# A change to a kernel

A Trainium2 kernel in Tile for eight cores. Each change is traced through the code before it is run; then its result is given, and at the end why.

## The inputs

From the reference program:

~~~python
D_MODEL = 1024
BATCH = 1
SEQ = 512
DEPTH = 2
N_GROUPS = 4
MIX_WIDTH = D_MODEL
GROUP_WIDTH = MIX_WIDTH // N_GROUPS
HEAD_DIM = 64
GROUP_HEADS = GROUP_WIDTH // HEAD_DIM
Q_BLOCK = 128
MLA_Q_LORA = 192
MLA_KV_LORA = 128
MLA_NOPE_DIM = 64
MLA_ROPE_DIM = 32
MLA_V_DIM = HEAD_DIM
ROPE_THETA = 10000.0
IDX_HEADS = 4
IDX_DIM = 32
DSA_TOPK = 256
NSA_KV_DIM = HEAD_DIM
CMP_LEN = 32
CMP_STRIDE = 16
SEL_LEN = 64
SEL_TOPN = 16
WINDOW = 512
EPS = 1e-6
NEG_INF = -1e30
kernel_name = "hymba_mla_fox_dsa_nsa_adaln"
PROJ_WIDTH = sum(w for _, w in SEGMENTS)
_drawn_inputs = setup_float32
def setup_float32(seed: int = 0) -> dict:
    key = jax.random.key(0)
    ks = jax.random.split(key, 20)
    f32 = jnp.float32
    nrm = lambda k, shape, s: jax.random.normal(k, shape, f32) * s
    D = D_MODEL
    return {
        "x": nrm(ks[0], (BATCH, SEQ, D), 1.0),
        "c": nrm(ks[1], (BATCH, D), 1.0),
        "rms_g": 1.0 + nrm(ks[2], (DEPTH, D), 0.05),
        "w_ada": nrm(ks[3], (DEPTH, D, 3 * D), 0.5 * D ** -0.5),
        "b_ada": nrm(ks[4], (DEPTH, 3 * D), 0.01),
        "w_in": nrm(ks[5], (DEPTH, D, PROJ_WIDTH), D ** -0.5),
        "mla_q_norm": 1.0 + nrm(ks[6], (DEPTH, MLA_Q_LORA), 0.05),
        "mla_w_uq": nrm(ks[7], (DEPTH, MLA_Q_LORA, GROUP_HEADS * (MLA_NOPE_DIM + MLA_ROPE_DIM)), MLA_Q_LORA ** -0.5),
        "mla_kv_norm": 1.0 + nrm(ks[8], (DEPTH, MLA_KV_LORA), 0.05),
        "mla_w_ukv": nrm(ks[9], (DEPTH, MLA_KV_LORA, GROUP_HEADS * (MLA_NOPE_DIM + MLA_V_DIM)), MLA_KV_LORA ** -0.5),
        "fox_b_f": 3.0 + nrm(ks[10], (DEPTH, GROUP_HEADS), 0.5),
        "nsa_cmp_pos": nrm(ks[11], (DEPTH, 2, CMP_LEN, NSA_KV_DIM), 0.1),
        "nsa_cmp_w1": nrm(ks[12], (DEPTH, 2, CMP_LEN * NSA_KV_DIM, NSA_KV_DIM), (CMP_LEN * NSA_KV_DIM) ** -0.5),
        "nsa_cmp_w2": nrm(ks[13], (DEPTH, 2, NSA_KV_DIM, NSA_KV_DIM), NSA_KV_DIM ** -0.5),
        "out_norm_g": 1.0 + nrm(ks[14], (DEPTH, MIX_WIDTH), 0.05),
        "w_out": nrm(ks[15], (DEPTH, MIX_WIDTH, D), MIX_WIDTH ** -0.5),
        "final_g": 1.0 + nrm(ks[16], (D,), 0.05),
    }
def setup_float32(seed=0):
    import zlib
    import numpy as np
    out = dict(_drawn_inputs(seed))
    spreads = {}
    factors = {'b_ada': 2.789,
     'mla_q_norm': 8.0,
     'mla_kv_norm': 5.253,
     'fox_b_f': 11.797,
     'nsa_cmp_pos': 4.664,
     'out_norm_g': 3.214}
    for name, (base, spread) in spreads.items():
        noise = np.random.default_rng([zlib.crc32(name.encode()), seed]).standard_normal(out[name].shape)
        drawn = base * np.exp(spread * noise) if base else spread * noise
        out[name] = __import__('jax').numpy.asarray(drawn.astype(out[name].dtype))
    for name, factor in factors.items():
        out[name] = (out[name] * factor).astype(out[name].dtype)
    return out
def setup_inputs():
    return {k: jnp.asarray(v).astype(jnp.bfloat16) for k, v in setup_float32(0).items()}
~~~

## The kernel

This version passes the check below. Parts that the changes do not touch are left out, as marked.

~~~python
import numpy as np
import concourse.bass as bass
from concourse import mybir
BF = mybir.dt.bfloat16
F32 = mybir.dt.float32
AF = mybir.ActivationFunctionType
ALU = mybir.AluOpType
AX = mybir.AxisListType.X
NEG = -1.0e30
EPS = 1e-6
R8 = [list(range(8))]
C_QLAT, C_LAT, C_KR = 0, 192, 320
C_FQ, C_FK, C_FV, C_FF = 352, 608, 864, 1120
C_DQ, C_DK, C_DV = 1124, 1380, 1636
# ... lines 15 to 17 left out
CHUNKS = [(1892, 2312), (0, 352), (2312, 2708), (608, 1124), (1380, 1892), (352, 608), (1124, 1380), (2708, 3732)]
# ... lines 19 to 21 left out
def _tables():
# ... lines 23 to 25 left out
    cb = np.zeros((128, 704), np.float32)
    cb[:, 0:128] = np.eye(128)
    lf = np.zeros((128, 2, 128), np.float32)
# ... lines 29 to 50 left out
    pcl = np.zeros((8, 4, 512), np.float32)
# ... lines 52 to 71 left out
def kernel(tc, ins, outs):
    nc = tc.nc
    cb_t, pcb_t, pcf_t, pcl_t = _tables()
    cb_d = nc.inline_tensor(cb_t, name="tab_cb")
    pcb_d = nc.inline_tensor(pcb_t, name="tab_pcb")
    pcf_d = nc.inline_tensor(pcf_t, name="tab_pcf")
    pcl_d = nc.inline_tensor(pcl_t, name="tab_pcl")
# ... lines 79 to 85 left out
class _K:
    def __init__(self, tc, nc, ins, outs, cp, wp, sb, pS, pT, pO, pM):
        self.tc, self.nc, self.ins, self.outs = tc, nc, ins, outs
        self.cp, self.wp, self.sb = cp, wp, sb
        self.pS, self.pT, self.pO, self.pM = pS, pT, pO, pM
    def S(self, shape=None, dt=F32):
        return self.pS.tile(shape or [128, 512], dt, name="psS", tag="S")
    def T(self, shape, dt=BF):
        return self.pT.tile(shape, dt, name="psT", tag="T")
    def O(self, shape, dt=F32):
        return self.pO.tile(shape, dt, name="psO", tag="O")
# ... lines 97 to 120 stand in the diff
        d["uq1"] = wp.tile([128, 384], BF, name=f"uq1_{l}")
        d["uq2"] = wp.tile([64, 384], BF, name=f"uq2_{l}")
        d["ukv"] = wp.tile([128, 512], BF, name=f"ukv_{l}")
        nc.sync.dma_start(d["uq1"][:], ins["mla_w_uq"][l, 0:128, :])
        nc.sync.dma_start(d["uq2"][:], ins["mla_w_uq"][l, 128:192, :])
        nc.sync.dma_start(d["ukv"][:], ins["mla_w_ukv"][l])
        d["c1"] = wp.tile([128, 2, 16, 64], BF, name=f"c1_{l}", tag="c1")
        d["c2"] = wp.tile([64, 2, 64], BF, name=f"c2_{l}")
        d["cpos"] = wp.tile([16, 2, 128], BF, name=f"cpos_{l}")
        return d
    def load_cmp_w(self, l):
        nc, ins, d = self.nc, self.ins, self.SW[l]
        nc.sync.dma_start(d["cpos"][:], ins["nsa_cmp_pos"][l].rearrange("a (j t) d -> j a (t d)", t=2))
        nc.sync.dma_start(d["c2"][:], ins["nsa_cmp_w2"][l].rearrange("a k n -> k a n"))
        for a in range(2):
            nc.sync.dma_start(d["c1"][:, a], ins["nsa_cmp_w1"][l, a].rearrange("(j p) n -> p j n", p=128))
# ... lines 137 to 154 stand in the diff
        nc.scalar.dma_start(vr[50:52, :], ins["mla_q_norm"][:, 0:128])
        nc.scalar.dma_start(vr[52:54, 0:64], ins["mla_q_norm"][:, 128:192])
# ... lines 157 to 190 stand in the diff
        self.pairid = cb[:, 640:704]
        self.augr_nsa, self.pcf, self.pcl = augr_nsa, pcf, pcl
        pair = cp.tile([128, 128], F32, name="pair")
        nc.vector.tensor_copy(pair[:, 0:64], self.pairid)
        nc.vector.tensor_copy(pair[:, 64:128], self.pairid)
# ... lines 196 to 203 stand in the diff
            g["idx"] = cp.tile([96, 8, 64], BF, name=f"g_idx{l}")
            g["augm"] = cp.tile([128, 512], BF, name=f"g_augm{l}")
            g["lf"] = cp.tile([4, 8, 64], F32, name=f"g_lf{l}")
            g["k1"] = cp.tile([128, 3, 8, 64], BF, name=f"g_k1{l}")
            g["cmp"] = cp.tile([128, 2, 8, 32], BF, name=f"g_cmp{l}")
            g["k2"] = cp.tile([128, 4, 8, 64], BF, name=f"g_k2{l}")
            g["v1"] = cp.tile([128, 8, 260], BF, name=f"g_v1{l}")
            g["v2"] = cp.tile([128, 8, 260], BF, name=f"g_v2{l}")
            g["mod"] = cp.tile([128, 8, 3], F32, name=f"g_mod{l}")
            nc.gpsimd.tensor_copy(g["augm"][0:64], augr_nsa[0:64, 0:512])
            G.append(g)
        self.G = G
# ... lines 216 to 221 left out
        self.qblk = cp.tile([128, 4, 128], BF, name="qblk")
        nc.gpsimd.memset(self.qblk[:], 0.0)
        self.augl_mla = cp.tile([128, 2, 128], BF, name="augl_mla")
        nc.gpsimd.tensor_copy(self.augl_mla[0:64], self.aug_al[0:64])
        self.augr_fox = cp.tile([100, 512], BF, name="augr_fox")
        nc.gpsimd.memset(self.augr_fox[:], 0.0)
        nc.gpsimd.tensor_copy(self.augr_fox[0:64], augr_nsa[0:64, 0:512])
        self.augr_dsa = cp.tile([66, 512], BF, name="augr_dsa")
        nc.gpsimd.tensor_copy(self.augr_dsa[64:66], augr_nsa[64:66, 0:512])
        self.vp = []
# ... lines 232 to 246 left out
        nc.vector.tensor_scalar(t2[:], t2[:], 1.0, None, ALU.add)
        nc.vector.reciprocal(t2[:], t2[:])
        nc.vector.tensor_tensor(t2[:], t1[:], t2[:], ALU.mult)
        sc = cp.tile([128, 8, 2], BF, name="sc")
        nc.vector.tensor_copy(sc[:, :, 0], t2[:])
        nc.vector.tensor_tensor(sc[:, :, 1], t2[:], sc[:, :, 0], ALU.subtract)
        x = cp.tile([128, 512], F32, name="x0")
        nc.vector.tensor_copy(x[:], xb[:])
# ... lines 255 to 267 stand in the diff
            self.bcast(yall[:], y[:], "R p f -> S p R f")
        for h in range(2):
            nc.sync.dma_start(self.outs[0][0, :, h * 512:(h + 1) * 512].rearrange("(r t) c -> t r c", r=8),
                              yall[h * 64:(h + 1) * 64])
    def bcast(self, dst, src, pat, acq=None):
        s = self.sems.pop(0)
        inc = self.cc.remote_dma_broadcast_einops(dst, src, remote_sem=s, repeat=pat)
        self.cc.wait_inc(s, inc, acquire=[dst if acq is None else acq])
    def mod(self, l, wada, sc):
        nc, sb = self.nc, self.sb
        ps = self.M([128, 3, 2])
        for b in range(3):
            for k in range(8):
                nc.tensor.matmul(ps[:, b], wada[:, k, b * 128:(b + 1) * 128], sc[:, k], start=(k == 0), stop=(k == 7))
        m = self.cp.tile([128, 3], F32, name=f"mod{l}")
        nc.vector.tensor_tensor(m[:], ps[:, :, 0], self.vt[:, 40 + 3 * l:43 + 3 * l], ALU.add)
        nc.vector.tensor_tensor(m[:], ps[:, :, 1], m[:], ALU.add)
        self.bcast(self.G[l]["mod"][:], m[:], "R p c -> S p R c")
    def mod_post(self, l):
        nc = self.nc
        mt = self.G[l]["mod"][:].rearrange("p r c -> p (r c)")
        a = self.cp.tile([128, 8], F32, name=f"moda{l}")
        nc.vector.scalar_tensor_tensor(a[:], mt[:, 8:16], 1.0, self.vt[:, 8 * l:8 * l + 8], ALU.add, ALU.mult)
        return a, mt[:, 0:8], mt[:, 16:24]
# ... lines 292 to 299 left out
        g = self.cp.tile([128, 512], F32, name=f"gate{l}", tag="gate")
        nc.scalar.copy(g[:], ps[:])
        return g
    def prep(self, l):
        nc, sb, d, vt = self.nc, self.sb, self.SW[l], self.vt
# ... lines 305 to 315 left out
        wc1 = self.wp.tile([128, 2, 512], BF, name=f"wc1_{l}")
        wc2 = self.wp.tile([64, 2, 512], BF, name=f"wc2_{l}")
# ... lines 318 to 322 left out
        ps = self.S()
        for h in range(4):
            nc.tensor.matmul(ps[0:64, h * 128:(h + 1) * 128], uqT[:, h, 128:192], ukT[:, h, :], start=True, stop=True)
        nc.scalar.copy(wc2[:, 0], ps[0:64])
        nc.vector.tensor_tensor(wc2[:, 1], ps[0:64], wc2[:, 0], ALU.subtract)
        wr1 = self.wp.tile([128, 4, 32], BF, name=f"wr1_{l}")
        wr2 = self.wp.tile([64, 4, 32], BF, name=f"wr2_{l}")
        for wr, uq in ((wr1, d["uq1"]), (wr2, d["uq2"])):
# ... lines 331 to 340 stand in the diff
        pT = sb.tile([128, 2, 16], BF, name="cposT", tag="cposT")
        nc.scalar.copy(pT[:], pp[:])
        ps = self.M([64, 2])
        for a in range(2):
            for j in range(16):
# ... lines 346 to 352 stand in the diff
        ss = sb.tile([128, 1], F32, name="ss", tag="ss")
        nc.scalar.activation(junk[:], x[:], AF.Square, accum_out=ss[:])
        ps = self.M([128, 1])
        nc.tensor.matmul(ps[:], self.pair[:], ss[:], start=True, stop=True)
        r = sb.tile([128, 1], F32, name="rr", tag="rr")
        nc.vector.tensor_scalar(r[:], ps[:], 1.0 / n, EPS, ALU.mult, ALU.add)
        nc.scalar.activation(r[:], r[:], AF.Ln)
        nc.scalar.activation(r[:], r[:], AF.Exp, scale=-0.5)
# ... lines 361 to 363 left out
    def projT(self, l, out, c0, n, w=None, hi=False, cut=None):
        w = self.w(l, c0, n) if w is None else w
        hs = self.hp(hi)
        for k in range(8):
            for i, h in enumerate(hs):
                self.nc.tensor.matmul(out, w[:, k, :], h[:, k, :] if cut is None else h[:].rearrange("p k (i t) -> p k t i", t=2)[:, k, cut, :],
                                      start=(k == 0 and i == 0), stop=(k == 7 and i == len(hs) - 1))
    def projTM(self, l, out, segs, hi=False):
        hs = self.hp(hi)
        for k in range(8):
            for i, h in enumerate(hs):
# ... lines 375 to 399 stand in the diff
        nc.vector.tensor_tensor(hL[:], hF[:], hT[:], ALU.subtract)
        self.hT, self.hL = hT, hL
        ps = self.M([32, 64])
        self.projT(l, ps[:], C_IK, 32, hi=True)
        ip = sb.tile([96, 64], BF, name="ip", tag="ip")
        nc.scalar.copy(ip[0:32], ps[:])
        nc.scalar.copy(ip[64:96], ps[:])
        nc.vector.tensor_tensor(ip[32:64], ps[:], ip[0:32], ALU.subtract)
# ... lines 408 to 411 left out
        iq = sb.tile([96, 256], BF, name="iq", tag="iq")
# ... lines 413 to 421 left out
        nc.vector.tensor_scalar(wcol[64:128], pgv[64:128, :, 1], 0.5, None, ALU.mult)
        gl = sb.tile([128, 6], F32, name="gl", tag="gl")
        nc.vector.tensor_scalar(gl[:], pg[:, 4:10], -40.0, None, ALU.max)
        wpm = sb.tile([128, 2, 64], F32, name="wpm", tag="wpm")
        for t in range(2):
            nc.vector.tensor_scalar(wpm[:, t, :], self.pairid, wcol[:, t:t + 1], None, ALU.mult)
        nc.scalar.activation(gl[:], gl[:], AF.Exp, scale=-1.0)
        nc.gpsimd.tensor_scalar(gl[:], gl[:], 1.0, None, ALU.add)
# ... lines 430 to 435 stand in the diff
            for i, h in enumerate(hs):
                nc.tensor.matmul(ps[0:64, 0:320], h[:, k, :], self.w(l, C_QLAT, 320)[:, k, :],
                                 start=(k == 0 and i == 0), stop=(k == 7 and i == len(hs) - 1))
        st = sb.tile([64, 2], F32, name="st", tag="st")
        jk = sb.tile([64, 192], F32, name="jk", tag="jk")
        nc.scalar.activation(jk[:, 0:128], ps[0:64, 192:320], AF.Square, accum_out=st[:, 1:2])
        nc.scalar.activation(jk[:], ps[0:64, 0:192], AF.Square, accum_out=st[:, 0:1])
        nc.vector.tensor_scalar(st[:, 0:1], st[:, 0:1], 1.0 / 192, EPS, ALU.mult, ALU.add)
# ... lines 444 to 449 left out
        pt = self.T([128, 3, 64], F32)
# ... lines 451 to 468 left out
        pv = self.S([128, 256])
# ... lines 470 to 476 left out
        pk = self.S([128, 2, 64])
# ... lines 478 to 489 left out
        self.projT(l, pr[64:96, 0, :], C_KR, 32, hi=P)
        self.projT(l, pr[64:96, 1, :], 0, 0, w=d["wkr"][:], hi=P)
        cos, sin = self.pcf[64:96, 0:64], self.pcf[64:96, 64:128]
        kt = sb.tile([96, 2, 64], F32, name="kt", tag="kt")
        nc.vector.tensor_tensor(kt[64:96, 0], pr[64:96, 0], cos, ALU.mult)
        nc.vector.tensor_tensor(kt[64:96, 1], pr[64:96, 1], sin, ALU.mult)
        kpe = sb.tile([128, 64], BF, name="kpe", tag="kpe")
        nc.vector.tensor_tensor(kt[64:96, 0], kt[64:96, 0], kt[64:96, 1], ALU.add)
# ... lines 498 to 536 stand in the diff
                self.projT(l, pq[t * 64:(t + 1) * 64, h, :], C_NQ + 64 * h, 64, hi=P)
        nq = sb.tile([128, 2, 128], BF, name="nq", tag="nq")
        nc.scalar.mul(nq[:].rearrange("p a b -> p (a b)"), pq[:].rearrange("p a b -> p (a b)"), 0.125)
        pq = self.S([128, 4, 64])
        combos = ((0, 0), (0, 1), (1, 0))
        for h in range(4):
            for i, (a_, b_) in enumerate(combos):
                hc = slice(h * 128, (h + 1) * 128)
                nc.tensor.matmul(pq[:, h, :], d["wc1"][:, a_, hc], ql1[:, b_], start=(i == 0), stop=False)
                nc.tensor.matmul(pq[:, h, :], d["wc2"][:, a_, hc], ql2[:, b_], start=False, stop=(i == 2))
        qm = sb.tile([128, 2, 256], BF, name="qm", tag="qm")
# ... lines 548 to 553 left out
        for i, (w1, w2) in enumerate(((u1, u2), (d["wr1"], d["wr2"]))):
# ... lines 555 to 558 left out
        qt = sb.tile([96, 2, 4, 64], F32, name="qt", tag="qt")
        nc.vector.tensor_tensor(qt[64:96, 0], pr[64:96, 0], cos.unsqueeze(1).broadcast_to([32, 4, 64]), ALU.mult)
        nc.vector.tensor_tensor(qt[64:96, 1], pr[64:96, 1], sin.unsqueeze(1).broadcast_to([32, 4, 64]), ALU.mult)
# ... lines 562 to 567 stand in the diff
                zc = self.w(l, C_Z, 1024)[:, k, :].rearrange("p (m c) -> p m c", m=4)[:, :, h * 128:(h + 1) * 128]
                nc.tensor.matmul(pz[h * 64:(h + 1) * 64, :], hT[:, k, :], zc, start=(k == 0), stop=(k == 7))
        zs = sb.tile([128, 512], F32, name="zs", tag="qt")
        nc.vector.tensor_scalar(zs[:], pz[:], -40.0, None, ALU.max)
        ze = sb.tile([128, 512], F32, name="ze", tag="ze")
        nc.scalar.activation(ze[:], zs[:], AF.Exp, scale=-1.0)
        nc.scalar.activation(ze[:], ze[:], AF.Ln, bias=1.0)
# ... lines 575 to 608 stand in the diff
        nc.vector.tensor_scalar(r4[:], ps[:], 1.0 / 256, EPS, ALU.mult, ALU.add)
        nc.scalar.activation(r4[:], r4[:], AF.Ln)
        nc.scalar.activation(r4[:], r4[:], AF.Exp, scale=-0.5)
        szv = sz[:].rearrange("p (m c) -> p m c", m=4)
        odt, idn = (F32, self.identf[:]) if P else (BF, self.ident)
        og = sb.tile([128, 4, 128], odt, name="og", tag="hF")
        pt = self.T([128, 4, 2, 64], odt)
# ... lines 616 to 631 left out
        po = self.S()
        for i, o in enumerate(oTs):
# ... lines 634 to 636 left out
                                     start=(k == 0 and i == 0), stop=(k == 7 and i == len(oTs) - 1))
        t = sb.tile([128, 512], F32, name="resid", tag="junk")
# ... lines 639 to 645 stand in the diff
            s = self.S()
            n = len(mms[t])
            for i, (lt, rh) in enumerate(mms[t]):
                nc.tensor.matmul(s[:], lt, rh, start=(i == 0), stop=(i == n - 1))
            nm = sb.tile([128, 1], F32, name="nm", tag="nm", bufs=4)
            nc.vector.tensor_reduce(nm[:], s[:], AX, ALU.max, negate=True)
# ... lines 652 to 664 stand in the diff
                for t in range(2):
                    sl = slice(t * 64, (t + 1) * 64)
                    v = vseg(hh) * 65
# ... lines 668 to 673 stand in the diff
        for t in range(2):
            sl = slice(t * 64, (t + 1) * 64)
# ... lines 676 to 682 stand in the diff
        for t in range(2):
# ... lines 684 to 695 stand in the diff
            pairs = G["cmp"][:, a].rearrange("p r c -> p (r c)")
            for j in range(16):
                nc.tensor.matmul(ps[:, a, :], d["c1"][:, a, j, :], pairs[:, j:j + 8 * 30 + 1:8], start=(j == 0), stop=(j == 15))
        hx = sb.tile([64, 2, 31], F32, name="hx", tag="hx")
        for a in range(2):
            nc.vector.tensor_scalar(hx[:, a], ps[:, a], d["cbias"][:, a:a + 1], -40.0, ALU.add, ALU.max)
        he = sb.tile([64, 2, 31], F32, name="he", tag="he")
        nc.scalar.activation(he[:], hx[:], AF.Exp, scale=-1.0)
        nc.scalar.activation(he[:], he[:], AF.Ln, bias=1.0)
# ... lines 705 to 710 stand in the diff
        kc = sb.tile([64, 31], BF, name="kc", tag="kc")
        nc.scalar.copy(kc[:], ps[:, 0, 0:31])
        nc.vector.tensor_copy(self.vc[:, 0:64], ps[0:31, 1, :])
        s = self.S([128, 2, 32])
        for t in range(2):
            nc.tensor.matmul(s[:, t, 0:31], nq[0:64, t, :], kc[:], start=True, stop=False)
            nc.tensor.matmul(s[:, t, 0:31], self.aug_al[0:66, t, :], self.augr_nsa[:, 512:543], start=False, stop=True)
        nm = sb.tile([128, 2], F32, name="nmc", tag="nmc")
        nc.vector.tensor_reduce(nm[:], s[:, :, 0:31], AX, ALU.max, negate=True)
# ... lines 720 to 725 stand in the diff
        ptS = sb.tile([31, 2, 128], BF, name="ptc", tag="ptc")
        nc.vector.tensor_copy(ptS[:], pt[:])
        O = [self.O([128, 2, 65]), self.O([128, 2, 65])]
# ... lines 729 to 735 stand in the diff
        nc.gpsimd.tensor_tensor(lm[:], G["lf"][:].rearrange("p r c -> p (r c)"), self.pcl[:], ALU.mult)
        cs = sb.tile([4, 512], F32, name="cs", tag="ze")
        nc.vector.tensor_tensor_scan(cs[:], lm[:], lm[:], 0.0, ALU.add, ALU.bypass)
        nc.gpsimd.tensor_scalar(lm[:], cs[:], -1.0, cs[:, 511:512], ALU.mult, ALU.add)
        hi = sb.tile([4, 512], BF, name="hi", tag="hi")
        nc.gpsimd.tensor_copy(hi[:], lm[:])
        nc.gpsimd.tensor_copy(self.augr_fox[64:68], hi[:])
        nc.gpsimd.tensor_tensor(self.augr_fox[96:100], lm[:], hi[:], ALU.subtract)
    def topk_scores(self, l, iq, wpm):
        nc, sb, G = self.nc, self.sb, self.G[l]
        rel = []
        for t in range(2):
            s = self.S()
            nc.tensor.matmul(s[:], iq[:, t * 128:(t + 1) * 128], G["idx"][:].rearrange("p r c -> p (r c)"), start=True, stop=True)
            rl = sb.tile([128, 512], F32, name="rl", tag="rl", bufs=2)
            nc.scalar.activation(rl[:], s[:], AF.Relu)
            rel.append(rl)
        s = self.S([128, 256])
        for t in range(3):
            for h in range(2):
                ks = slice(h * 256, (h + 1) * 256)
                if t < 2:
                    nc.tensor.matmul(s[h * 64:(h + 1) * 64, :], wpm[:, t, :], rel[t][:, ks], start=(t == 0), stop=False)
                else:
                    nc.tensor.matmul(s[h * 64:(h + 1) * 64, :], self.ident[0:64, 0:64], self.augr_nsa[0:64, ks], start=False, stop=True)
        sc = sb.tile([128, 256], F32, name="sc_i", tag="sc_i")
        nc.scalar.copy(sc[:], s[:])
        wk = sb.tile([128, 256], F32, name="wk", tag="wk")
# ... lines 764 to 775 stand in the diff
        bx = sb.tile([64, 129], F32, name="bx", tag="bx")
        nc.vector.tensor_copy(bx[:], top[64:128, :])
        by = sb.tile([64, 129], F32, name="by", tag="by")
        nc.vector.tensor_tensor(by[:], top[0:64, :], bx[:, ::-1], ALU.min)
# ... lines 780 to 801 left out
~~~

## The check

Each version is built for the chip and then run in the instruction-level simulator with its race detector on. The run must end, and the outputs must be finite and agree with the reference within bounds. A version can fail by a data race, a semaphore race, a deadlock, NaN or inf, wrong values, a read of memory that it has not written, or a refusal by the build. The simulator fills memory that was never written with NaN and refuses most reads of bytes that still belong to an earlier tile. Tile gives a tile its slot at its first write; tiles of one tag take their slots in the order in which the code first writes them, while other ready work may be reordered; a deadlock over slots is found when the kernel is built.

## Change 1, to the kernel above

~~~diff
--- before.py
+++ after.py
@@ -97,24 +97,31 @@
     def M(self, shape, dt=F32):
         return self.pM.tile(shape, dt, name="psM", tag="M")
     def w(self, l, c0, n):
-        for (a, b), t in zip(CHUNKS, self.W[l]):
+        for i, (a, b) in enumerate(CHUNKS):
             if a <= c0 and c0 + n <= b:
-                return t[:, :, c0 - a:c0 - a + n]
+                return self.W[l][i][:, :, c0 - a:c0 - a + n]
         raise AssertionError((c0, n))
-    def load_w(self, l):
+    def gate(self, t):
+        n = self.ngate
+        self.ngate += 1
+        if t.dtype == F32:
+            self.nc.sync.dma_start(self.gate_t[0:1, n:n + 1], t)
+        else:
+            self.nc.sync.dma_start(self.gate_b[0:1, n:n + 1], t)
+    def load_w(self, l, which):
         nc = self.nc
-        Wl = []
-        for i, (a, b) in enumerate(CHUNKS):
+        Wl = self.W.setdefault(l, {})
+        for i in which:
+            a, b = CHUNKS[i]
             n = b - a
             t = self.wp.tile([128, 8, n], BF, name=f"w{i}_{l}", tag="wzo" if i == 7 else f"w{i}", bufs=2 if i == 0 else 1)
             src = self.ins["w_in"][l, :, a:b].rearrange("(k p) n -> p k n", p=128)
             if n > 600:
-                nc.sync.dma_start(t[:, 0:4, :], src[:, 0:4, :])
-                nc.sync.dma_start(t[:, 4:8, :], src[:, 4:8, :])
+                for q in range(4):
+                    nc.sync.dma_start(t[:, 2 * q:2 * q + 2, :], src[:, 2 * q:2 * q + 2, :])
             else:
                 nc.sync.dma_start(t[:], src)
-            Wl.append(t)
-        self.W[l] = Wl
+            Wl[i] = t
     def load_small_w(self, l):
         nc, wp, ins = self.nc, self.wp, self.ins
         d = {}
@@ -137,18 +144,20 @@
     def load_wout(self, l):
         t = self.wp.tile([128, 8, 1024], BF, name=f"wout_{l}", tag="wzo")
         src = self.ins["w_out"][l].rearrange("(k p) n -> p k n", p=128)
-        self.nc.sync.dma_start(t[:, 0:4], src[:, 0:4])
-        self.nc.sync.dma_start(t[:, 4:8], src[:, 4:8])
+        for q in range(4):
+            self.nc.sync.dma_start(t[:, 2 * q:2 * q + 2], src[:, 2 * q:2 * q + 2])
         self.WO[l] = t
     def run(self, cb_d, pcb_d, pcf_d, pcl_d):
         nc, tc, ins, cp, wp, sb = self.nc, self.tc, self.ins, self.cp, self.wp, self.sb
         self.W, self.WO, self.SW = {}, {}, {}
+        wada = [wp.tile([128, 8, 384], BF, name=f"wada{l}", tag="wada") for l in range(2)]
+        nc.sync.dma_start(wada[0][:], ins["w_ada"][0].rearrange("(k p) n -> p k n", p=128))
         vr = cp.tile([64, 128], BF, name="vr")
         nc.gpsimd.memset(vr[:], 0.0)
+        cb = cp.tile([128, 704], BF, name="cb")
         nc.scalar.dma_start(vr[32:40, :], ins["c"][0].rearrange("(k p) -> k p", p=128))
+        nc.scalar.dma_start(cb[:], cb_d[:, :])
         nc.scalar.dma_start(vr[40:46, :], ins["b_ada"].rearrange("l (b p) -> (l b) p", p=128))
-        cb = cp.tile([128, 704], BF, name="cb")
-        nc.scalar.dma_start(cb[:], cb_d[:, :])
         nc.scalar.dma_start(vr[0:16, :], ins["rms_g"].rearrange("l (k p) -> (l k) p", p=128))
         nc.scalar.dma_start(vr[16:32, :], ins["out_norm_g"].rearrange("l (k p) -> (l k) p", p=128))
         nc.scalar.dma_start(vr[48:50, :], ins["mla_kv_norm"][:, :])
@@ -157,34 +166,17 @@
         xb = sb.tile([128, 512], BF, name="xb")
         for h in range(2):
             nc.sync.dma_start(xb[h * 64:(h + 1) * 64, :], ins["x"][0, :, h * 512:(h + 1) * 512])
-        wada = []
-        for l in range(2):
-            t = wp.tile([128, 8, 384], BF, name=f"wada{l}", tag="wada")
-            wada.append(t)
-        nc.sync.dma_start(wada[0][:], ins["w_ada"][0].rearrange("(k p) n -> p k n", p=128))
         pid = nc.sync.partition_id()
         augr_nsa = cp.tile([66, 544], BF, name="augr_nsa")
         nc.sync.dma_start(augr_nsa[:], pcb_d[bass.ds(pid * 66, 66), :])
         pcf = cp.tile([128, 129], F32, name="pcf")
         nc.sync.dma_start(pcf[:], pcf_d[bass.ds(pid * 128, 128), :])
         pcl = cp.tile([4, 512], F32, name="pcl")
-        nc.sync.dma_start(pcl[:], pcl_d[bass.ds(pid * 4, 4), :])
         fbT = cp.tile([4, 2], BF, name="fbT")
-        with nc.allow_non_contiguous_dma(reason="eight elements"):
-            nc.sync.dma_start(fbT[:], ins["fox_b_f"].rearrange("l h -> h l"))
         self.SW[0] = self.load_small_w(0)
-        self.load_w(0)
-        self.load_cmp_w(0)
-        nc.sync.dma_start(wada[1][:], ins["w_ada"][1].rearrange("(k p) n -> p k n", p=128))
-        self.load_wout(0)
-        fgb = cp.tile([128, 512], BF, name="fgb")
-        self.SW[1] = self.load_small_w(1)
-        self.load_w(1)
-        self.load_cmp_w(1)
-        self.load_wout(1)
-        for h in range(2):
-            nc.sync.dma_start(fgb[h * 64:(h + 1) * 64, :],
-                              ins["final_g"][h * 512:(h + 1) * 512].unsqueeze(0).broadcast_to([64, 512]))
+        self.gate_t = cp.tile([1, 64], F32, name="gate_t")
+        self.ngate = 0
+        self.load_w(0, [0, 1])
         self.ident = cb[:, 0:128]
         self.aug_fox = cb[:, 128:384].rearrange("p (t c) -> p t c", t=2)
         self.aug_al = cb[:, 384:640].rearrange("p (t c) -> p t c", t=2)
@@ -196,8 +188,7 @@
         self.pair = pair
         self.identf = cp.tile([128, 128], F32, name="identf")
         nc.vector.tensor_copy(self.identf[:], self.ident)
-        self.fbT = cp.tile([4, 2], F32, name="fbTf")
-        nc.gpsimd.tensor_copy(self.fbT[:], fbT[:])
+        self.gate_b = cp.tile([1, 64], BF, name="gate_b")
         G = []
         for l in range(2):
             g = {}
@@ -255,13 +246,44 @@
         with tc.collective(replica_groups=R8, shared_outs=shared, sems=2 * 9 + 1) as cc:
             self.cc = cc
             self.sems = list(cc.sems)
-            for l in range(2):
-                self.mod(l, wada[l], sc)
-                if l == 0:
-                    self.prep(0)
-                    x = self.layer(0, x)
-                else:
-                    x = self.layer(1, x)
+            self.mod(0, wada[0], sc)
+            self.prep(0)
+            self.gate(self.G[0]["mod"][0:1, 7, 2:3])
+            self.load_w(0, [2])
+            nc.sync.dma_start(pcl[:], pcl_d[bass.ds(pid * 4, 4), :])
+            with nc.allow_non_contiguous_dma(reason="eight elements"):
+                nc.sync.dma_start(fbT[:], ins["fox_b_f"].rearrange("l h -> h l"))
+            self.fbT = cp.tile([4, 2], F32, name="fbTf")
+            nc.gpsimd.tensor_copy(self.fbT[:], fbT[:])
+            self.gate(self.W[0][1][0:1, 7, 351:352])
+            self.load_w(0, [3])
+            self.gate(self.W[0][2][0:1, 7, 395:396])
+            self.load_w(0, [4])
+            self.gate(self.W[0][3][0:1, 7, 515:516])
+            self.load_w(0, [5, 6])
+            self.gate(self.W[0][4][0:1, 7, 511:512])
+            self.load_cmp_w(0)
+            self.SW[1] = self.load_small_w(1)
+            self.gate(self.W[0][6][0:1, 7, 255:256])
+            self.load_w(0, [7])
+            fgb = cp.tile([128, 512], BF, name="fgb")
+            for h in range(2):
+                nc.sync.dma_start(fgb[h * 64:(h + 1) * 64, :],
+                                  ins["final_g"][h * 512:(h + 1) * 512].unsqueeze(0).broadcast_to([64, 512]))
+            nc.sync.dma_start(wada[1][:], ins["w_ada"][1].rearrange("(k p) n -> p k n", p=128))
+            self.load_w(1, [0])
+            self.gate(self.G[0]["v2"][0:1, 7, 259:260])
+            self.load_wout(0)
+            self.load_w(1, [1, 2, 3, 4, 5, 6])
+            def mid():
+                self.mod(1, wada[1], sc)
+                self.prep(1)
+            x = self.layer(0, x, mid)
+            def late():
+                self.load_cmp_w(1)
+                self.load_w(1, [7])
+                self.load_wout(1)
+            x = self.layer(1, x, late)
             r = self.rms_scale(x, 1024.0)
             y = sb.tile([128, 512], BF, name="y")
             nc.vector.scalar_tensor_tensor(y[:], x[:], r[:], fgb[:], ALU.mult, ALU.mult)
@@ -331,10 +353,9 @@
             v = uq[:].rearrange("p (h c) -> p h c", h=4)
             nc.gpsimd.tensor_scalar(wr[:, :, 0:16], v[:, :, 80:96], -1.0, None, ALU.mult)
             nc.gpsimd.tensor_copy(wr[:, :, 16:32], v[:, :, 64:80])
-        kr = self.w(l, C_KR, 32)
-        wkr = self.wp.tile([128, 8, 32], BF, name=f"wkr_{l}")
-        nc.gpsimd.tensor_scalar(wkr[:, :, 0:16], kr[:, :, 16:32], -1.0, None, ALU.mult)
-        nc.gpsimd.tensor_copy(wkr[:, :, 16:32], kr[:, :, 0:16])
+        d.update(wc1=wc1, wc2=wc2, wr1=wr1, wr2=wr2)
+    def prep_cmp(self, l):
+        nc, sb, d = self.nc, self.sb, self.SW[l]
         pp = self.T([128, 2, 16])
         for a in range(2):
             nc.tensor.transpose(pp[:, a, :], d["cpos"][:, a, :], self.ident[0:16, 0:16])
@@ -346,7 +367,7 @@
                 nc.tensor.matmul(ps[:, a:a + 1], d["c1"][:, a, j, :], pT[:, a, j:j + 1], start=(j == 0), stop=(j == 15))
         cbias = self.wp.tile([64, 2], F32, name=f"cbias_{l}")
         nc.scalar.copy(cbias[:], ps[:])
-        d.update(wc1=wc1, wc2=wc2, wr1=wr1, wr2=wr2, wkr=wkr, cbias=cbias)
+        d.update(cbias=cbias)
     def rms_scale(self, x, n):
         nc, sb = self.nc, self.sb
         junk = sb.tile([128, 512], F32, name="junk", tag="junk")
@@ -375,25 +396,27 @@
                 for g, (c0, n) in enumerate(segs):
                     self.nc.tensor.matmul(out[g * 64:(g + 1) * 64], h[:, k, :], self.w(l, c0, n)[:, k, :],
                                           start=(k == 0 and i == 0), stop=(k == 7 and i == len(hs) - 1))
-    def layer(self, l, x):
+    def layer(self, l, x, mid):
         nc, tc, sb, cp, G = self.nc, self.tc, self.sb, self.cp, self.G[l]
         d = self.SW[l]
-        a, shift, gate = self.mod_post(l)
         r = self.rms_scale(x, 1024.0)
         P = l == 0
         xn = sb.tile([128, 512], F32, name="xn", tag="xn")
         nc.vector.tensor_scalar(xn[:], x[:], r[:], None, ALU.mult)
-        pt = self.T([128, 4, 2, 64], F32)
-        for j in range(4):
-            nc.tensor.transpose(pt[:, j].rearrange("p a b -> p (a b)"), xn[:, j * 128:(j + 1) * 128], self.identf[:])
         hF = sb.tile([128, 8, 64], F32, name="hF", tag="hF")
-        for j in range(4):
-            for h in range(2):
-                k = h * 4 + j
-                if j % 2 == 0:
-                    nc.vector.tensor_scalar(hF[:, k, :], pt[:, j, h, :], a[:, k:k + 1], shift[:, k:k + 1], ALU.mult, ALU.add)
-                else:
-                    nc.scalar.activation(hF[:, k, :], pt[:, j, h, :], AF.Identity, bias=shift[:, k:k + 1], scale=a[:, k:k + 1])
+        a, shift, gate = self.mod_post(l)
+        for g in range(2):
+            pt = self.T([128, 2, 2, 64], F32)
+            for i in range(2):
+                j = 2 * g + i
+                nc.tensor.transpose(pt[:, i].rearrange("p a b -> p (a b)"), xn[:, j * 128:(j + 1) * 128], self.identf[:])
+            for i in range(2):
+                for h in range(2):
+                    k = h * 4 + 2 * g + i
+                    if g == 0:
+                        nc.vector.tensor_scalar(hF[:, k, :], pt[:, i, h, :], a[:, k:k + 1], shift[:, k:k + 1], ALU.mult, ALU.add)
+                    else:
+                        nc.scalar.activation(hF[:, k, :], pt[:, i, h, :], AF.Identity, bias=shift[:, k:k + 1], scale=a[:, k:k + 1])
         hT = sb.tile([128, 8, 64], BF, name="hT", tag="hT")
         hL = sb.tile([128, 8, 64], BF, name="hL", tag="hL")
         nc.vector.tensor_copy(hT[:], hF[:])
@@ -430,6 +453,11 @@
         gts = sb.tile([128, 2, 3], F32, name="gts", tag="gts")
         nc.vector.reciprocal(gts[:].rearrange("p a b -> p (a b)"), gl[:])
         nc.gpsimd.tensor_scalar(gts[:, :, 0], gts[:, :, 0], self.pcf[:, 128:129], None, ALU.mult)
+        kr = self.w(l, C_KR, 32)
+        wkr = self.wp.tile([128, 8, 32], BF, name=f"wkr_{l}")
+        nc.gpsimd.tensor_scalar(wkr[:, :, 0:16], kr[:, :, 16:32], -1.0, None, ALU.mult)
+        nc.gpsimd.tensor_copy(wkr[:, :, 16:32], kr[:, :, 0:16])
+        d["wkr"] = wkr
         ps = self.S()
         hs = self.hp(P)
         for k in range(8):
@@ -498,39 +526,6 @@
         nc.vector.tensor_copy(kpe[64:96], kt[64:96, 0])
         nc.vector.tensor_tensor(kpe[96:128], kt[64:96, 0], kpe[64:96], ALU.subtract)
         self.bcast(G["augm"][64:128].rearrange("p (r c) -> p r c", r=8), kpe[64:128], "R p c -> S p R c", acq=G["augm"][64:128])
-        self.topk_scores(l, iq, wpm)
-        pk = self.S([128, 4, 64])
-        for b in range(2):
-            self.projT(l, pk[:, b, :], C_FK + 128 * b, 128, hi=P)
-        pf = self.M([4, 64])
-        self.projT(l, pf[:], C_FF, 4, hi=P)
-        for b in range(2):
-            self.projT(l, pk[:, 2 + b, :], C_DK + 128 * b, 128, hi=P)
-        kp2 = sb.tile([128, 4, 64], BF, name="kp2", tag="kp2")
-        nc.scalar.copy(kp2[:], pk[:])
-        self.bcast(G["k2"][:], kp2[:], "R p a c -> S p a R c")
-        pv = self.S([128, 256])
-        self.projTM(l, pv[:, 0:128], [(C_FV, 128), (C_FV + 128, 128)], hi=P)
-        self.projTM(l, pv[:, 128:256], [(C_DV, 128), (C_DV + 128, 128)], hi=P)
-        nc.scalar.copy(self.vp[1][:, :, 0:64], pv[:].rearrange("p (s c) -> p s c", s=4))
-        self.bcast(G["v2"][:], self.vp[1][:].rearrange("p s c -> p (s c)"), "R p f -> S p R f")
-        zf = sb.tile([4, 64], F32, name="zf", tag="zf")
-        za = sb.tile([4, 64], F32, name="za", tag="za")
-        nc.scalar.activation(zf[:], pf[:], AF.Identity, bias=self.fbT[:, l:l + 1])
-        nc.scalar.activation(za[:], zf[:], AF.Abs)
-        nc.scalar.activation(za[:], za[:], AF.Exp, scale=-1.0)
-        nc.scalar.activation(za[:], za[:], AF.Ln, bias=1.0)
-        nc.gpsimd.tensor_scalar(zf[:], zf[:], 0.0, None, ALU.min)
-        lp = sb.tile([4, 64], F32, name="lp", tag="lp")
-        nc.gpsimd.tensor_tensor(lp[:], zf[:], za[:], ALU.subtract)
-        self.bcast(G["lf"][:], lp[:], "R p c -> S p R c")
-        pq = self.S([128, 4, 64])
-        for b in range(2):
-            self.projT(l, pq[:, b, :], C_FQ + 128 * b, 128, hi=P)
-        for b in range(2):
-            self.projT(l, pq[:, 2 + b, :], C_DQ + 128 * b, 128, hi=P)
-        nc.scalar.mul(self.qblk[0:64, :, 0:64], pq[0:64], 0.125)
-        nc.vector.tensor_scalar(self.qblk[64:128, :, 64:128], pq[64:128], 0.125, None, ALU.mult)
         pq = self.S([128, 4, 64])
         for h in range(4):
             for t in range(2):
@@ -562,6 +557,72 @@
         nc.gpsimd.tensor_tensor(self.augl_mla[64:96].rearrange("p t c -> p (t c)"),
                                 qt[64:96, 0].rearrange("p h c -> p (h c)"), qt[64:96, 1].rearrange("p h c -> p (h c)"), ALU.add)
         nc.gpsimd.tensor_copy(self.augl_mla[96:128], self.augl_mla[64:96])
+        self.topk_scores(l, iq, wpm)
+        pk = self.S([128, 4, 64])
+        for b in range(2):
+            self.projT(l, pk[:, b, :], C_FK + 128 * b, 128, hi=P)
+        pf = self.M([4, 64])
+        self.projT(l, pf[:], C_FF, 4, hi=P)
+        for b in range(2):
+            self.projT(l, pk[:, 2 + b, :], C_DK + 128 * b, 128, hi=P)
+        kp2 = sb.tile([128, 4, 64], BF, name="kp2", tag="kp2")
+        nc.scalar.copy(kp2[:], pk[:])
+        self.pump(2)
+        self.bcast(G["k2"][:], kp2[:], "R p a c -> S p a R c")
+        pv = self.S([128, 256])
+        self.projTM(l, pv[:, 0:128], [(C_FV, 128), (C_FV + 128, 128)], hi=P)
+        self.projTM(l, pv[:, 128:256], [(C_DV, 128), (C_DV + 128, 128)], hi=P)
+        nc.scalar.copy(self.vp[1][:, :, 0:64], pv[:].rearrange("p (s c) -> p s c", s=4))
+        self.bcast(G["v2"][:], self.vp[1][:].rearrange("p s c -> p (s c)"), "R p f -> S p R f")
+        zf = sb.tile([4, 64], F32, name="zf", tag="zf")
+        za = sb.tile([4, 64], F32, name="za", tag="za")
+        nc.scalar.activation(zf[:], pf[:], AF.Identity, bias=self.fbT[:, l:l + 1])
+        nc.scalar.activation(za[:], zf[:], AF.Abs)
+        nc.scalar.activation(za[:], za[:], AF.Exp, scale=-1.0)
+        nc.scalar.activation(za[:], za[:], AF.Ln, bias=1.0)
+        nc.gpsimd.tensor_scalar(zf[:], zf[:], 0.0, None, ALU.min)
+        lp = sb.tile([4, 64], F32, name="lp", tag="lp")
+        nc.gpsimd.tensor_tensor(lp[:], zf[:], za[:], ALU.subtract)
+        self.bcast(G["lf"][:], lp[:], "R p c -> S p R c")
+        if l == 0:
+            mid()
+        oall = sb.tile([128, 4, 128], F32, name="oall", tag="oall")
+        self.oall = oall
+        sq = sb.tile([128, 4, 128], F32, name="junk2", tag="junk")
+        ss = sb.tile([128, 4], F32, name="ss4", tag="ss4")
+        def square(m):
+            nc.scalar.activation(sq[:, m], oall[:, m], AF.Square, accum_out=ss[:, m:m + 1])
+        def nsa(part):
+            return [[(nq[part, t, :], G["k1"][part, 1]), (self.aug_al[0:66, t, :], self.augr_nsa[:, 0:512])] for t in range(2)]
+        s_sel = self.att_a(nsa(slice(0, 64)))
+        self.pump(1)
+        pq = self.S([128, 4, 64])
+        for b in range(2):
+            self.projT(l, pq[:, b, :], C_FQ + 128 * b, 128, hi=P)
+        for b in range(2):
+            self.projT(l, pq[:, 2 + b, :], C_DQ + 128 * b, 128, hi=P)
+        nc.scalar.mul(self.qblk[0:64, :, 0:64], pq[0:64], 0.125)
+        nc.vector.tensor_scalar(self.qblk[64:128, :, 64:128], pq[64:128], 0.125, None, ALU.mult)
+        self.pump(1)
+        s_win = self.att_a(nsa(slice(64, 128)))
+        t_sel = self.att_b(s_sel)
+        self.pump(1)
+        self.prep_cmp(l)
+        cm = self.cmp_hidden(l)
+        O = self.att_c(t_sel, G["v1"], lambda h: 2)
+        self.fin_nsa(O, gts, 1, first=True)
+        self.pump(1)
+        s_mla = self.att_a([[(qm[:, 0, t * 128:(t + 1) * 128], G["k1"][:, 0]), (qm[:, 0, t * 128:(t + 1) * 128], G["k1"][:, 2]),
+                             (qm[:, 1, t * 128:(t + 1) * 128], G["k1"][:, 0]), (self.augl_mla[:, t, :], G["augm"][:])] for t in range(2)])
+        t_win = self.att_b(s_win)
+        self.pump(1)
+        cm = self.cmp_scores(l, cm, nq)
+        O = self.att_c(t_win, G["v1"], lambda h: 3)
+        self.fin_nsa(O, gts, 2)
+        self.pump(1)
+        self.fox_bias(l)
+        if l == 1:
+            mid()
         pz = self.S()
         for k in range(8):
             for h in range(2):
@@ -575,34 +636,28 @@
         nc.scalar.activation(ze[:], ze[:], AF.Exp, scale=-1.0)
         sz = sb.tile([128, 512], F32, name="sz", tag="sz")
         nc.gpsimd.tensor_tensor(sz[:], zs[:], ze[:], ALU.mult)
+        s_fox = self.att_a([[(self.qblk[:, t, :], G["k2"][:, t]), (self.aug_fox[0:100, t, :], self.augr_fox[:])] for t in range(2)])
+        t_mla = self.att_b(s_mla)
+        self.pump(1)
+        O = self.cmp_out(cm)
+        self.fin_nsa(O, gts, 0)
+        square(3)
+        self.pump(1)
+        O = self.att_c(t_mla, G["v1"], lambda h: h)
+        self.fin(O, 0)
+        square(0)
+        self.pump(16)
         gfull = self.gate_rows(l, gate)
-        oall = sb.tile([128, 4, 128], F32, name="oall", tag="oall")
-        self.oall = oall
-        self.cmp_branch(l, nq, gts)
-        O = self.attn([[(nq[0:64, t, :], G["k1"][0:64, 1]), (self.aug_al[0:66, t, :], self.augr_nsa[:, 0:512])] for t in range(2)],
-                      G["v1"], lambda h: 2)
-        self.fin_nsa(O, gts, 1)
-        O = self.attn([[(nq[64:128, t, :], G["k1"][64:128, 1]), (self.aug_al[0:66, t, :], self.augr_nsa[:, 0:512])] for t in range(2)],
-                      G["v1"], lambda h: 3)
-        self.fin_nsa(O, gts, 2)
-        O = self.attn([[(qm[:, 0, t * 128:(t + 1) * 128], G["k1"][:, 0]), (qm[:, 0, t * 128:(t + 1) * 128], G["k1"][:, 2]),
-                        (qm[:, 1, t * 128:(t + 1) * 128], G["k1"][:, 0]), (self.augl_mla[:, t, :], G["augm"][:])] for t in range(2)],
-                      G["v1"], lambda h: h)
-        self.fin(O, 0)
-        self.fox_bias(l)
-        O = self.attn([[(self.qblk[:, t, :], G["k2"][:, t]), (self.aug_fox[0:100, t, :], self.augr_fox[:])] for t in range(2)],
-                      G["v2"], lambda h: h)
+        self.topk_select(l)
+        t_fox = self.att_b(s_fox)
+        s_dsa = self.att_a([[(self.qblk[:, 2 + t, :], G["k2"][:, 2 + t]), (self.aug_al[0:66, t, :], self.augr_dsa[:])] for t in range(2)])
+        O = self.att_c(t_fox, G["v2"], lambda h: h)
         self.fin(O, 1)
-        self.topk_select(l)
-        O = self.attn([[(self.qblk[:, 2 + t, :], G["k2"][:, 2 + t]), (self.aug_al[0:66, t, :], self.augr_dsa[:])] for t in range(2)],
-                      G["v2"], lambda h: 2 + h)
+        square(1)
+        t_dsa = self.att_b(s_dsa)
+        O = self.att_c(t_dsa, G["v2"], lambda h: 2 + h)
         self.fin(O, 2)
-        if l == 0:
-            self.prep(1)
-        junk = sb.tile([128, 4, 128], F32, name="junk2", tag="junk")
-        ss = sb.tile([128, 4], F32, name="ss4", tag="ss4")
-        for m in (3, 0, 1, 2):
-            nc.scalar.activation(junk[:, m], oall[:, m], AF.Square, accum_out=ss[:, m:m + 1])
+        square(2)
         ps = self.M([128, 4])
         nc.tensor.matmul(ps[:], self.pair[:], ss[:], start=True, stop=True)
         r4 = sb.tile([128, 4], F32, name="r4", tag="r4")
@@ -639,7 +694,7 @@
         nc.vector.tensor_tensor(t[:], po[:], gfull[:], ALU.mult)
         nc.vector.tensor_tensor(x[:], t[:], x[:], ALU.add)
         return x
-    def attn(self, mms, vg, vseg):
+    def att_a(self, mms):
         nc, sb = self.nc, self.sb
         P = []
         for t in range(2):
@@ -652,13 +707,18 @@
             p = sb.tile([128, 512], BF, name="p", tag="p", bufs=4)
             nc.scalar.activation(p[:], s[:], AF.Exp, bias=nm[:])
             P.append(p)
+        return P
+    def att_b(self, P):
+        nc, sb = self.nc, self.sb
         pt = self.T([128, 8, 128])
         for t in range(2):
             for r in range(8):
                 nc.tensor.transpose(pt[t * 64:(t + 1) * 64, r, :], P[t][:, r * 64:(r + 1) * 64], self.ident)
         ptS = sb.tile([128, 8, 128], BF, name="ptS", tag="ptS", bufs=2)
-        nc.vector.tensor_copy(ptS[:, 0:4], pt[:, 0:4])
-        nc.scalar.copy(ptS[:, 4:8], pt[:, 4:8])
+        nc.scalar.copy(ptS[:], pt[:])
+        return ptS
+    def att_c(self, ptS, vg, vseg):
+        nc = self.nc
         O = [self.O([128, 2, 65]), self.O([128, 2, 65])]
         for hh in range(2):
             for r in range(8):
@@ -668,6 +728,9 @@
                     nc.tensor.matmul(O[t][sl, hh, :], ptS[sl, r, hh * 64:(hh + 1) * 64], vg[sl, r, v:v + 65],
                                      start=(r == 0), stop=(r == 7))
         return O
+    def pump(self, n):
+        for _ in range(n):
+            next(self.bg, None)
     def fin(self, O, m):
         nc, sb = self.nc, self.sb
         ri = sb.tile([128, 2, 1], F32, name="ri", tag="ri", bufs=2)
@@ -676,7 +739,7 @@
             nc.vector.reciprocal(ri[sl], O[t][sl, :, 64:65])
             nc.vector.tensor_tensor(self.oall[sl, m].rearrange("p (h c) -> p h c", h=2), O[t][sl, :, 0:64],
                                     ri[sl].broadcast_to([64, 2, 64]), ALU.mult)
-    def fin_nsa(self, O, gts, b):
+    def fin_nsa(self, O, gts, b, first=False):
         nc, sb = self.nc, self.sb
         ri = sb.tile([128, 2, 1], F32, name="ri2", tag="ri", bufs=2)
         dst = self.oall[:, 3].rearrange("p (h c) -> p h c", h=2)
@@ -684,12 +747,12 @@
             sl = slice(t * 64, (t + 1) * 64)
             nc.vector.reciprocal(ri[sl], O[t][sl, :, 64:65])
             nc.vector.tensor_tensor(ri[sl], ri[sl], gts[sl, :, b:b + 1], ALU.mult)
-            if b == 0:
+            if first:
                 nc.vector.tensor_tensor(dst[sl], O[t][sl, :, 0:64], ri[sl].broadcast_to([64, 2, 64]), ALU.mult)
             else:
                 for hh in range(2):
                     nc.vector.scalar_tensor_tensor(dst[sl, hh], O[t][sl, hh, 0:64], ri[sl, hh], dst[sl, hh], ALU.mult, ALU.add)
-    def cmp_branch(self, l, nq, gts):
+    def cmp_hidden(self, l):
         nc, sb, G, d = self.nc, self.sb, self.G[l], self.SW[l]
         ps = self.M([64, 2, 31])
         for a in range(2):
@@ -705,6 +768,9 @@
         nc.scalar.activation(he[:], he[:], AF.Exp, scale=-1.0)
         hs = sb.tile([64, 2, 31], BF, name="hs", tag="hs")
         nc.gpsimd.tensor_tensor(hs[:], hx[:], he[:], ALU.mult)
+        return hs
+    def cmp_scores(self, l, hs, nq):
+        nc, sb, G, d = self.nc, self.sb, self.G[l], self.SW[l]
         ps = self.M([64, 2, 64])
         nc.tensor.matmul(ps[:, 0, 0:31], d["c2"][:, 0, :], hs[:, 0, :], start=True, stop=True)
         nc.tensor.matmul(ps[0:31, 1, :], hs[:, 1, :], d["c2"][:, 1, :], start=True, stop=True)
@@ -720,6 +786,9 @@
         p = sb.tile([128, 2, 32], BF, name="pc", tag="pc")
         for t in range(2):
             nc.scalar.activation(p[:, t, 0:31], s[:, t, 0:31], AF.Exp, bias=nm[:, t:t + 1])
+        return p
+    def cmp_out(self, p):
+        nc, sb = self.nc, self.sb
         pt = self.T([31, 2, 128])
         for t in range(2):
             nc.tensor.transpose(pt[:, t, :], p[:, t, 0:31], self.ident)
@@ -729,7 +798,7 @@
         for t in range(2):
             for hh in range(2):
                 nc.tensor.matmul(O[t][t * 64:(t + 1) * 64, hh, :], ptS[:, t, hh * 64:(hh + 1) * 64], self.vc[:], start=True, stop=True)
-        self.fin_nsa(O, gts, 0)
+        return O
     def fox_bias(self, l):
         nc, sb, G = self.nc, self.sb, self.G[l]
         lm = sb.tile([4, 512], F32, name="lm", tag="qt")
@@ -764,12 +833,15 @@
         nc.vector.tensor_copy(wk[:], s[:])
         top = sb.tile([128, 129], F32, name="top", tag="top")
         nc.gpsimd.memset(top[:, 0:1], 3.0e38)
-        for i in range(16):
-            m8 = top[:, 1 + 8 * i:9 + 8 * i]
-            nc.vector.max(m8, wk[:])
-            if i < 15:
-                nc.vector.match_replace(wk[:], m8, wk[:], -3.0e38)
         self.sc_i, self.top = sc, top
+        def rounds():
+            for i in range(16):
+                m8 = top[:, 1 + 8 * i:9 + 8 * i]
+                nc.vector.max(m8, wk[:])
+                if i < 15:
+                    nc.vector.match_replace(wk[:], m8, wk[:], -3.0e38)
+                yield
+        self.bg = rounds()
     def topk_select(self, l):
         nc, sb = self.nc, self.sb
         sc, top = self.sc_i, self.top
~~~

### Trace

**Step 1. Hunks in order.**
- `w`, `load_w`: `self.W[l]` becomes a dict. Chunks are chosen by `which`, and wide chunks load in four DMAs. Tags w0..w6 and wzo.
- `gate` (new): a one-element SBUF-to-SBUF DMA on sync into `gate_t` or `gate_b`.
- `load_wout`: four DMAs, tag wzo.
- `run`, setup: `wada` moves first, most weight loads leave, and `gate_t`, `gate_b`, `ngate` appear.
- `run`, collective: `mod(0)`, `prep(0)`, gated loads, then `layer(0, x, mid)` and `layer(1, x, late)`.
- `prep`: `wkr` moves into `layer`; the `cpos`/`c1` part becomes `prep_cmp`.
- `layer`: transpose in two T tiles; the top-k, K/V and Q sections move; `mid()` is called at a different place in each layer.
- Attention splits into `att_a`, `att_b`, `att_c`; the cmp branch splits into three; `fin_nsa` takes `first`; top-k becomes a generator run by `pump`.

**Step 2. Does `w` always find its chunk?** Chunk 1 is (0, 352), so `C_QLAT` with 320 and `C_KR` = 320 with 32 both fit. Dict keys match the `enumerate` index. Layer 0 has indices 0 to 7 before `layer(0)`. Layer 1 gets 0 to 6 beforehand, and 7 comes from `late`, ahead of `zc = self.w(l, C_Z, 1024)`. Every lookup finds a key.

**Step 3. Are the gate indices inside their tiles?** Chunk widths are 352, 396, 516, 512, 256 for chunks 1, 2, 3, 4, 6. The last columns used are 351, 395, 515, 511, 255. `mod` is [128, 8, 3] and `[0:1, 7, 2:3]` fits; `v2` is [128, 8, 260] and 259 fits. Seven gates use columns 0 to 6 of 64. Each source and destination has one dtype, so sync needs no cast.

**Step 4. Who writes the bytes each gate reads?** `mod(0)` broadcasts into `G[0]["mod"]` before its gate. W[0][1] is loaded in setup; chunks 2, 3, 4 and 6 are each loaded before their gates. The last one is `self.gate(self.G[0]["v2"][0:1, 7, 259:260])`. The printed writer of `v2` is `self.bcast(G["v2"][:], ...)` inside `layer`, and `x = self.layer(0, x, mid)` stands later in the code. Tile derives a read-after-write from code order, so this read does not wait for that broadcast. On the printed lines, partition 0, elements 7·260+259 of `v2`, has no writer before the read. A fill in the left-out lines 216 to 221 or 232 to 246 cannot be excluded, so this is a strong suspicion, not yet the certain finding. Remote arrivals into the same bytes are also not visibly ordered with the read.

**Step 5. Layer 0 compressed branch.** `load_cmp_w(0)` is called in `run` before `layer(0)`. `prep_cmp(0)` reads `d["cpos"]` and `d["c1"]`, and `cmp_scores` reads `d["c2"]`, all after their DMAs. Sound for layer 0.

**Step 6. Layer 1 compressed branch: who writes `cpos_1`, `c1_1`, `c2_1`?** `self.SW[1] = self.load_small_w(1)` issues DMAs for `uq1`, `uq2`, `ukv`; for `c1`, `c2`, `cpos` it makes only `wp.tile(...)` handles. Their DMAs are in `load_cmp_w`. The old code called `load_cmp_w(1)` in setup; that line is removed. The only new call for layer 1 is inside `late`, passed as `mid` to `layer(1, ...)`.

In `layer`, with l = 1, the `if l == 0: mid()` does not fire. Then come `self.prep_cmp(l)` and `cm = self.cmp_hidden(l)`, later `self.cmp_scores(l, cm, nq)`, then `self.fox_bias(l)`, and only then `if l == 1: mid()`. So:
- the transpose `nc.tensor.transpose(pp[:, a, :], d["cpos"][:, a, :], ...)` for a = 0 and 1 reads `cpos_1` with no write before it;
- the cbias matmuls, j = 0 to 15, read `c1_1` unwritten;
- `cmp_hidden` reads `c1_1` again, and `cmp_scores` reads `c2_1`.

Could a schedule move the loads ahead? No: in code order the DMAs follow these reads, so they are writes after reads and Tile holds them behind. A slot comes at the first write, so `c1_1` has none when the read is met. The fault is certain on every schedule.

**Step 7. Slots of wzo.** First writes run w7_0, wout_0, w7_1, wout_1. `load_wout(0)` is coded before layer 0's z projection, the last reader of w7_0; other ready DMAs may pass it. `late` loads w7_1 before layer 1's `pz`; wout_1 then waits for that projection, which depends on no wout_1 byte. No cycle appears.

**Step 8. Top-k rounds.** `self.bg` is set by `topk_scores` before the first `pump(2)`. `pump(16)` before `topk_select` exhausts all 16 rounds, and `next(self.bg, None)` tolerates the end. `top` is complete when read.

**Step 9. Live `p` tiles, four buffers.** `s_sel` 2 and `s_win` 2 make 4. `att_b(s_sel)` frees 2 before `s_mla`, and `att_b(s_win)` frees 2 before `s_fox`. `att_b(s_mla)` precedes `s_dsa`. The count never exceeds four.

**Step 10. Shared sb tags.** In tag qt the order is now `qt`, `lm`, `zs`; `lm` is last read by `fox_bias`, before `zs` is written. In tag ze, `cs` is read out before `ze`. `sq` in tag junk is first written at `square(3)`, after `rms_scale` ended with its junk.

**Step 11. NSA accumulation and PSUM.** The first writer of `oall[:, 3]` is now branch 1, with `first=True`; branches 2 and 0 add. The O pair of each branch is read by `fin_nsa` before the next pair is taken. `pt` in F32 is 2·2·64·4 = 1024 bytes, within a 2 KiB bank.

**Step 12. `wkr` and semaphores.** `d["wkr"]` is set before `projT(..., w=d["wkr"][:])`. Every core pops the semaphores in the same code order, and broadcasts are unchanged in number.

**Step 13. Weighing.** Two reads precede their writers: the `v2` gate, where an unseen fill is possible, and layer 1's `cpos`, `c1`, `c2`, where the printed lines show no earlier writer. Both are reads of unwritten memory. A builder might phrase a read of a slotless tile as a refusal or a stuck schedule, but the nature of the fault is a read before any write, so that is the forecast.

Verdict before the run: it reads memory that it has not written, or goes out of bounds (chance of passing: 4 in 100).

### Result

The version read memory that it had not written, or went out of bounds.

~~~text
concourse.bass_interp.WorkerFailure: Worker process crashed during simulation: 1 (exit code 1), 2 (exit code 1), 3 (exit code 1), 4 (exit code 1), 5 (exit code 1), 6 (exit code 1), 7 (exit code 1), 8 (exit code 1)
Worker 1 raised RuntimeError: Attempt to read data for sbuf tensor g_v20_168 (id: 34) accessed memory that's uninitialized
(The other workers' errors are in this exception's `raised`, and on stderr.)
~~~

## Trying a fix

Steps 4 and 6 found both reads. `g_v20_168` is `G[0]["v2"]`, gated before its broadcast; the repair needs that gate, with its loads, behind the broadcast, hence in `mid`. The same slip hits layer 1's `cpos`, `c1`, `c2`: `load_cmp_w(1)` must precede `layer(1)`.

~~~diff
--- before.py
+++ after.py
@@ -273,13 +273,13 @@
             nc.sync.dma_start(wada[1][:], ins["w_ada"][1].rearrange("(k p) n -> p k n", p=128))
             self.load_w(1, [0])
-            self.gate(self.G[0]["v2"][0:1, 7, 259:260])
-            self.load_wout(0)
-            self.load_w(1, [1, 2, 3, 4, 5, 6])
             def mid():
+                self.gate(self.G[0]["v2"][0:1, 7, 259:260])
+                self.load_wout(0)
+                self.load_w(1, [1, 2, 3, 4, 5, 6])
                 self.mod(1, wada[1], sc)
                 self.prep(1)
             x = self.layer(0, x, mid)
+            self.load_cmp_w(1)
             def late():
-                self.load_cmp_w(1)
                 self.load_w(1, [7])
                 self.load_wout(1)
~~~

The gate now follows `self.bcast(G["v2"][:], ...)`, whose `acquire` makes it wait for the arrivals, and element 7, 259 is covered. Layer 1's compression weights are written before `prep_cmp(1)`. `c1_1` waits for `c1_0`'s readers, already coded; `w5_1` and `w6_1` wait for layer 0 readers coded after `mid`, as in the passing order. No tile is added. The remaining risk is a slot cycle or a shared tag in left-out lines of `prep`. Chance of passing: 77 in 100.

The patched version passed the check.

The pass confirms that with both moves in place no unwritten read remains in this check; it was not run on a chip. No run tested either move alone. The patch cures both reads. It gives up the early coding of `load_wout(0)` and the `load_w(1, [1, 2, 3, 4, 5, 6])` loads, and takes `load_cmp_w(1)` out of `late`. The try's "hence in `mid`" and "must precede `layer(1)`" are stricter than the rule: by code order alone, the gate may stand anywhere after the broadcast of `v2`, and `load_cmp_w(1)` anywhere ahead of layer 1's `prep_cmp`. The forecast's worry about tags in `prep` was a guess at left-out lines; it did not come true.

## Why change 1 failed

The deciding rule is code order together with the acquire: `wait_inc(..., acquire=[dst])` executes nothing and makes this core's later accesses of `dst` wait for the count. A read coded ahead of the broadcast is not made to wait for that count. Before the change there was no gate, and `load_cmp_w(1)` stood in setup, ahead of both layers.

The second fault rests on the same code order: a DMA coded after a read of its tile is a write after a read, and Tile holds it behind that read. No failing run reached it.

On a chip the gated value goes to `gate_b`, for which the printed lines show no reader, and the gate would merely fail to delay the loads, while peers' pushes could land during the read. That fault alone shows no wrong output. Layer 1's reads of `cpos`, `c1` and `c2` before their loads would give wrong values there; not run.

The trace in hindsight. The forecast was right. Step 4 found the reported read and left open a fill in the left-out lines; the message closes that doubt, since the bytes were uninitialized. Step 13 set step 6's fault beside it without choosing; the gate is coded ahead of `layer(0, ...)`, while step 6's reads stand in layer 1. Step 6 stands on the printed code, but no failing run reached it; the patched version does not have it, because `load_cmp_w(1)` runs between the two layers. Step 7's "last reader of w7_0" for the z projection agrees with the printed lines; part of `gate_rows` is left out, so a later reader there is not excluded by the print. The steps that decide the case, 4 and 6, hold.

To carry over. When loads or gating reads are moved ahead of a call, list for each moved read the line that first writes those bytes and check that it stands earlier in code order; an acquire on a broadcast protects only later accesses. Do the same for a load that is moved behind a call: list its readers inside that call.
